# A change to a kernel

A Trainium2 kernel in raw Bass. Each change is traced through the code before it is run; then its result is given, and at the end why.

## The inputs

From the reference program:

~~~python
D_MODEL = 1024
BATCH = 1
SEQ = 256
DEPTH = 1
SSM_WIDTH = D_MODEL // 2
SSM_GROUP = 16
SSM_GROUPS = SSM_WIDTH // SSM_GROUP
SSM_STATE = 64
DT_MIN = 1e-3
DT_MAX = 1e-1
ATTN_HEADS = 8
HEAD_DIM = 64
ATTN_WIDTH = ATTN_HEADS * HEAD_DIM
MOBA_BLOCK = 256
MOBA_TOPK = 3
Q_CHUNK = 64
ROPE_THETA = 500000.0
ROT_DIM = HEAD_DIM // 4
IN_WIDTH = SSM_WIDTH + 3 * ATTN_WIDTH + 2 * D_MODEL
N_EXPERTS = 32
TOP_K = 4
D_FF = D_MODEL
SWIGLU_LIMIT = 7.0
SWIGLU_ALPHA = 1.702
EXPERT_ROWS = 256
RMS_EPS = 1e-5
kernel_name = 'hybrid_s5_moba_moe_block'
_drawn_inputs = setup_inputs
def setup_inputs(seed: int = 0) -> dict:
    key = jax.random.key(seed)
    ks = jax.random.split(key, 32)
    f32 = jnp.float32
    L, D, G, P, C = DEPTH, D_MODEL, SSM_GROUPS, SSM_STATE, SSM_GROUP
    def nrm(k, shape, scale):
        return jax.random.normal(k, shape, f32) * scale
    u01 = jax.random.uniform(ks[8], (L, G), f32)
    return {
        'x': nrm(ks[0], (BATCH, SEQ, D), 1.0),
        'c': nrm(ks[1], (BATCH, D), 1.0),
        'w_ada': nrm(ks[2], (L, D, 6 * D), D ** -0.5),
        'b_ada': nrm(ks[3], (L, 6 * D), 0.01),
        'g_mix': 1.0 + nrm(ks[4], (L, D), 0.01),
        'w_in': nrm(ks[5], (L, D, IN_WIDTH), D ** -0.5),
        'ssm_a_re': -0.5 + nrm(ks[6], (L, G, P), 0.01),
        'ssm_a_im': math.pi * jnp.arange(P, dtype=f32) + nrm(ks[7], (L, G, P), 0.01),
        'ssm_log_dt': math.log(DT_MIN) + u01 * (math.log(DT_MAX) - math.log(DT_MIN)),
        'ssm_b_re': nrm(ks[9], (L, G, P, C), (2 * C) ** -0.5),
        'ssm_b_im': nrm(ks[10], (L, G, P, C), (2 * C) ** -0.5),
        'ssm_c_re': nrm(ks[11], (L, G, C, P), (2 * P) ** -0.5),
        'ssm_c_im': nrm(ks[12], (L, G, C, P), (2 * P) ** -0.5),
        'ssm_d': nrm(ks[13], (L, SSM_WIDTH), 1.0),
        'w_glu': nrm(ks[14], (L, SSM_WIDTH, 2 * D), SSM_WIDTH ** -0.5),
        'w_attn_o': nrm(ks[15], (L, ATTN_WIDTH, D), ATTN_WIDTH ** -0.5),
        'w_out': nrm(ks[16], (L, D, D), D ** -0.5),
        'g_ffn': 1.0 + nrm(ks[17], (L, D), 0.01),
        'w_router': nrm(ks[18], (L, D, N_EXPERTS), D ** -0.5),
        'b_router': nrm(ks[19], (L, N_EXPERTS), 0.01),
        'w_gu': nrm(ks[20], (L, N_EXPERTS, D, 2 * D_FF), D ** -0.5),
        'b_gu': nrm(ks[21], (L, N_EXPERTS, 2 * D_FF), 0.01),
        'w_down': nrm(ks[22], (L, N_EXPERTS, D_FF, D), D_FF ** -0.5),
        'b_down': nrm(ks[23], (L, N_EXPERTS, D), 0.01),
        'g_final': 1.0 + nrm(ks[24], (D,), 0.01),
    }
def setup_inputs(seed=0):
    import zlib
    import numpy as np
    out = dict(_drawn_inputs(seed))
    spreads = {}
    factors = {'g_mix': 6.193,
     'ssm_a_re': 64.0,
     'ssm_log_dt': 20.947,
     'ssm_b_re': 22.472,
     'ssm_b_im': 32.195,
     'ssm_c_re': 25.152,
     'ssm_c_im': 22.018,
     'b_gu': 40.565,
     'b_down': 56.534,
     'g_final': 33.396,
     'ssm_a_im': 5.989,
     'g_ffn': 6.719,
     'b_router': 6.316}
    for name, (base, spread) in spreads.items():
        noise = np.random.default_rng([zlib.crc32(name.encode()), seed]).standard_normal(out[name].shape)
        drawn = base * np.exp(spread * noise) if base else spread * noise
        out[name] = jnp.asarray(drawn.astype(out[name].dtype))
    for name, factor in factors.items():
        out[name] = (out[name] * factor).astype(out[name].dtype)
    return out
~~~

## The kernel

This version passes the check below. Parts that the changes do not touch are left out, as marked.

~~~python
from contextlib import ExitStack
import numpy as np
import concourse.bass as bass
from concourse import mybir
F32 = mybir.dt.float32
I32 = mybir.dt.int32
ALU = mybir.AluOpType
ACT = mybir.ActivationFunctionType
AX = mybir.AxisListType
P = 128
D = 1024
T = 256
TT = T // P
KD = D // P
W = D // 2
# ... lines 16 to 20 left out
CAP = 64
# ... lines 22 to 37 left out
R_C, R_GMIX, R_D, R_ADA, R_WIDE, R_GFFN, R_ALL = 0, 8, 16, 20, 36, 68, 76
RUN = 4
H_COLS, H_SSM, H_ALL = P, P + R_ALL, 2 * P
# ... lines 41 to 60 left out
def head_layout(c, g_mix, ssm_d, b_ada, g_ffn, a_re, a_im, log_dt):
# ... lines 62 to 64 left out
    for at, v in ((R_C, c[0]), (R_GMIX, g_mix[0]), (R_D, ssm_d[0]), (R_ADA, b_ada[0, 0:2 * D])):
        cols[:, at:at + v.shape[0] // P] = v.reshape(-1, P).T
    wide = np.concatenate([b_ada[0, 2 * D:6 * D], g_ffn[0]]).reshape(-1, P, RUN)
# ... lines 68 to 71 left out
def first_layout(w_ada):
    w = w_ada[0, :, 0:2 * D].reshape(KD // 2, 2, P, 2, 2, RUN, P)
# ... lines 74 to 83 left out
def build(nc, x, w_ada, w_in, w_glu, w_attn_o, w_out, w_router, b_router, w_gu, b_gu, w_down, b_down, g_final,
# ... lines 85 to 91 left out
    x_tok = sb("x_tok", [P, TT, D])
    xn_tok = sb("xn_tok", [P, TT, D])
    hT = sb("hT", [P, KD, T])
    cst = sb("cst", [P, C_BIAS + D])
# ... lines 96 to 103 left out
    ident, cols = head[:, 0:P], head[:, H_COLS:H_COLS + R_ALL]
# ... lines 105 to 122 left out
    gaT = xn_tok[:, :, :].rearrange("p i d -> p (i d)").rearrange("p (m t) -> p m t", m=KD)
# ... lines 124 to 126 left out
    gate_mix, gate_ffn = gates[:, 0:D], gates[:, D:D + D // 2]
    tmp = sb("tmp", [P, 2, 512])
# ... lines 129 to 147 left out
    def down_pair(ap, g):
        return ap.rearrange("p (n q) -> p q n", q=4)[:, 2 * g:2 * g + 2, :]
    def rows_of(ap):
        return ap.rearrange("p (q n) -> p q n", q=2)
    def odd_last(ap):
        return ap.rearrange("p (m b) -> p b m", b=RUN)
    def halves(ap):
        return ap.rearrange("p (b m) -> p b m", b=RUN)
    def stored(k):
        return slice(P * (2 * (k % RUN) + k // RUN), P * (2 * (k % RUN) + k // RUN) + P)
    def b_sum(r):
        return tmp[:, r, 0:T].rearrange("p (s c) -> p s c", s=ST)
    b_in = kT.rearrange("p m t -> p (m t)")[:, 0:512].rearrange("p (r s c) -> p r s c", r=2, s=ST)
    work = gbT.rearrange("p m t -> p (m t)")[:, 0:10 * ST].rearrange("p (j s) -> p j s", s=ST)
    sprm = sb("sprm", [P, 5, ST])
    def state(j):
        return sprm[:, j, :] if j < 5 else work[:, j - 5, :]
    blk = z.rearrange("p b r n -> p (b r n)")
    Bblk = blk[:, 0:1024].rearrange("p (r s q c) -> p r s q c", r=2, s=ST, q=2)
    wide = 2048
    phases_at, mixer_at = (zone[:, 4 * wide * j:4 * wide * j + 4 * wide] for j in range(2))
    merged_at = phases_at[:, 2 * wide:3 * wide]
    xpart = zone[:, 16384:19456].bitcast(BF16).rearrange("p (c i d) -> p c i d", c=3, i=TT)
    hg = gates[:, 1536:2048].rearrange("p (f s) -> p f s", f=KD)
# ... lines 172 to 179 stand in the diff
    hotb = ptmp[:, CAP:2 * CAP]
# ... lines 181 to 187 stand in the diff
    wr = probs[:, 0:256].rearrange("p (k e) -> p k e", k=KD)
    rt = probs[:, 256:640].rearrange("p (j i e) -> p j i e", j=6, i=TT)
    lg = probs[:, 640:704].rearrange("p (i e) -> p i e", i=TT)
    brt = probs[:, 704:736]
    shift_row = lg[0:1, 0, :]
    top = probs[:, 736:752].rearrange("p (i n) -> p i n", i=TT)
    rs = probs[:, 752:760].rearrange("p (i n) -> p i n", i=TT)
    chunk = probs[:, 760:768]
    hot = sb("hot", [P, 3, 48])
    posI = sb("posI", [P, TT, COLS])
    slotI = sb("slotI", [P, COLS])
    itab = sb("itab", [1, 48], I32)
    icnt = sb("icnt", [1, 2], I32)
    ps = ctx.enter_context(nc.psum_tensor("ps", [P, 8, 512], F32))
    gfin = [ps[:, b, :] for b in (2, 4)]
    arrived = [sem(f"arrived{s}") for s in range(SLOTS)]
    gu_in = [sem(f"gu_in{s}") for s in range(2 * 4)]
    dn_in = [sem(f"dn_in{s}") for s in range(2)]
    w_used = sem("w_used")
    last_gu_in, last_dn_in, early_dn_in = sem("last_gu_in"), sem("last_dn_in"), sem("early_dn_in")
    last_scaled, last_out = sem("last_scaled"), sem("last_out")
    shift_set = sem("shift_set")
    names = """x_in const_in head_in late_in gfin_in out_stored ones_set cond_set sprm_sb Bblk_set
        BT_up BT_sb c_set phases modrow_sb modT_up mod1_sb sq1 xn1 xT_up
        hD_sb hA_sb proj_sb bu_up scanned xs_set xs_read rotated turned_up turned_sb sc_up negmax expd probs
        probsT_up probsT_sb o_up o_sb mod2_sb row_up row_sb y_skip gelu sig_ga sig_gb sigb_set ya_set
        yb_used merged out_up x1 sq2 xn2 x2T_up h2_sb logit_up top_set ex_set sel_set pos_up pos_sb pos_half rT_up
        rT_sb extra_set cum_up hot_set item_up item_sb hotb_set pick_set hg_up hg_sb gated sig_set
        act_set y_sb pw_up pw_sb pwT_set actT_up actT_sb comb_up comb_add sq3 fin_out
        curve_set angle_set pick_half hg_half up_c gate_s xh_set xr_set xm_set rstd_set
        x_split scale1_set turn turned row_max sqsum2 lnD lnA lnP
        cond_half ada_used Bsum_set mask_set phase_hi scale2_set hgl_up hgl_sb sums_set""".split()
    S = {n: sem(n) for n in names}
    def linker(eng, s):
        count = [0]
        def link(ins):
            count[0] += 1
            ins.then_inc(s, 1)
            eng.wait_ge(s, count[0])
        return link
    def square(eng, link, n, own):
        a, b = ecos[:, own, n // 2:n // 2 + 1], esin[:, own, n // 2:n // 2 + 1]
# ... lines 230 to 263 left out
    PRE = len(order)
    use_order = several("first", 0, 1, 2, 3) + several("in", 0) + several("first", 4, 5, 6, 7) + several("in", 2, 1, *range(3, 16))
    use_order += several("ao", 0, 1) + several("glu", 0, 1, 2, 3) + several("out", 0, 1, 2, 3)
    done = {o: n + 1 for n, o in enumerate(use_order)}
    USED = len(use_order)
    def source(kind, n):
        if kind == "first":
            return first_in[n].rearrange("p (k n) -> p k n", k=2)
        if kind == "ada":
            return ada[:, n % KD:n % KD + 1, 2 * D * (1 + n // KD):2 * D * (2 + n // KD)]
        if kind == "in":
            return win[:, 4 * (n % 2):4 * (n % 2) + 4, W * (n // 2):W * (n // 2) + W]
        if kind == "ao":
            return wao[:, :, W * n:W * n + W]
        if kind == "glu":
            j = (0, 2, 1, 3)[n]
            return glu[:, :, W * j:W * j + W]
        return wo[:, 2 * n:2 * n + 2, :]
    PROJ_BANK = (0, 2, 0, 2, 0, 0, 0, 4)
    TURN_BANK = (2, 0)
    MOD_BANK = {1: 6, 2: 2}
    LAST_BANK = (6, 0)
    GU_PIECES, DN_PIECES = 4, 2
    PASS = GU_PIECES + DN_PIECES
# ... lines 288 to 294 stand in the diff
        return ring[:, at_slot(n), :]
    def four(n):
        return ring[:, n:n + 4, :].rearrange("p s n -> p (s n)")
    gu_slots = [mixer_at, four(0), phases_at, four(8)]
    dn_slots = [four(4)[:, 2 * SLOT * j:2 * SLOT * j + 2 * SLOT] for j in range(2)]
    def gu_slot(par, j):
        return gu_slots[2 * par + j // 2].rearrange("p (k n) -> p k n", k=RUN)[:, 2 * (j % 2):2 * (j % 2) + 2, :]
    def dn_slot(j):
        return dn_slots[j].rearrange("p (k n) -> p k n", k=4)
    def slot(n, k):
        return held(n).rearrange("p (k n) -> p k n", k=k)
    with nc.Block() as block:
        @block.sync
        def _(sp):
            sp.dma_start(head[:, :], head_in[:, :]).then_inc(S["head_in"], 16)
            sp.dma_start(x_tok[:, :, :], x[0].rearrange("(i p) d -> p i d", p=P)).then_inc(S["x_in"], 16)
            def wait_free(n):
                if n >= SLOTS:
                    kind, number = order[n - SLOTS]
                    if kind == "ada":
                        sp.wait_ge(S["ada_used"], number + 1)
                    else:
                        sp.wait_ge(w_used, done[kind, number])
            def load_piece(n):
# ... lines 319 to 321 left out
                sp.dma_start(slot(n, src.shape[1]), src).then_inc(arrived[n % SLOTS], 16)
            def gu_rows(e):
                return w_gu[0, bass.ds(e, 1)].rearrange("e (a p b) n -> p (e a) b n", p=P, b=RUN)
            def dn_rows(e):
                return w_down[0, bass.ds(e, 1)].rearrange("e (h p q) n -> p (e h) q n", h=2, p=P)
            def load_gu(e, par, a):
                sp.dma_start(gu_slots[2 * par + a].rearrange("p (k n) -> p k n", k=RUN), gu_rows(e)[:, a]).then_inc(gu_in[GU_PIECES * par + 2 * a], 16)
            def fine_gu(e, par, j):
                b = 2 * (j % 2)
                sp.dma_start(gu_slot(par, j), gu_rows(e)[:, j // 2, b:b + 2]).then_inc(gu_in[GU_PIECES * par + j], 16)
            def load_dn(e, j):
                sp.dma_start(dn_slot(j), dn_rows(e)[:, j]).then_inc(dn_in[j], 16)
            def gu_row(e, par, j, b, s):
                k = 2 * (j % 2) + b
                sp.dma_start(gu_slot(par, j)[:, b:b + 1, :], gu_rows(e)[:, j // 2, k:k + 1]).then_inc(s, 16)
            def dn_two(e, j, b, s):
                sp.dma_start(dn_slot(j)[:, 2 * b:2 * b + 2, :], dn_rows(e)[:, j, 2 * b:2 * b + 2]).then_inc(s, 16)
            def half_gu(e, j, b):
                gu_row(e, e, j, b, gu_in[GU_PIECES * e + j])
            def half_dn(j, b):
                dn_two(0, j, b, dn_in[j])
            for n in range(place["in", 3] + 1):
                load_piece(n)
            sp.dma_start(cst[:, 0:C_ALL], const[:, :]).then_inc(S["const_in"], 16)
            sp.dma_start(b_in.rearrange("p r s c -> p (r s c)"), b_laid[:, :]).then_inc(S["const_in"], 16)
            sp.dma_start(CT.rearrange("p r m n -> p (r m n)"), c_laid[:, :]).then_inc(S["const_in"], 16)
            for n in range(place["in", 3] + 1, place["glu", 0]):
                load_piece(n)
            sp.wait_ge(S["sc_up"], HEADS // 2)
            half_gu(0, 0, 0)
            for n in range(place["glu", 0], place["ada", 8]):
                load_piece(n)
            sp.wait_ge(S["xs_read"], KW)
            half_gu(0, 1, 0), half_gu(0, 1, 1)
            for n in range(place["ada", 8], place["out", 0]):
                load_piece(n)
            sp.wait_ge(w_used, done["ao", 1])
            half_gu(0, 0, 1)
            for n in range(place["out", 0], PRE):
                load_piece(n)
            for j in range(4):
                wait_free(PRE + j)
                half_gu(0, 2 + j // 2, j % 2)
            for j in range(4):
                wait_free(PRE + 4 + j)
                half_dn(j // 2, j % 2)
            sp.wait_ge(S["merged"], 2)
            half_gu(1, 0, 0), half_gu(1, 0, 1), half_gu(1, 1, 1)
            for j in range(4):
                wait_free(PRE + 8 + j)
                half_gu(1, 2 + j // 2, j % 2)
# ... lines 373 to 380 stand in the diff
                    load_gu(e, par, a)
            def next_dn(i, e, part=range(DN_PIECES)):
                for j in part:
                    sp.wait_ge(w_used, i * PASS + (USED - PASS + GU_PIECES + j + 1))
                    load_dn(e, j)
            def next_fine_gu(e, par, part=range(GU_PIECES)):
                for j in part:
                    sp.wait_ge(w_used, e * PASS + (USED - 2 * PASS + j + 1))
# ... lines 389 to 401 stand in the diff
                next_dn(2 * q, 2 * q)
            with sp.Fori(AHEAD, HALF_AHEAD) as q:
                next_gu(2 * q, 2 * q, 0, (0,))
                next_dn(2 * q - 1, 2 * q - 1)
                next_gu(2 * q, 2 * q, 0, (1,))
                next_gu(2 * q + 1, 2 * q + 1, 1, (0,))
                next_dn(2 * q, 2 * q)
                next_gu(2 * q + 1, 2 * q + 1, 1, (1,))
            with sp.Fori(HALF_AHEAD, COARSE // 2) as q:
                next_dn(2 * q - 1, 2 * q - 1)
                next_gu(2 * q, 2 * q, 0)
                next_dn(2 * q, 2 * q)
                next_gu(2 * q + 1, 2 * q + 1, 1)
            next_dn(COARSE - 1, COARSE - 1)
            next_gu(COARSE, COARSE, 0)
            next_dn(COARSE, COARSE)
            for e in range(COARSE + 1, EXPERTS - 1):
                next_fine_gu(e, e % 2)
                next_dn(e, e)
            z = EXPERTS - 1
            next_fine_gu(z, 1, (0, 1, 2))
            sp.wait_ge(w_used, z * PASS + (USED - 2 * PASS + GU_PIECES))
            gu_row(z, 1, 3, 0, gu_in[GU_PIECES + 3]), gu_row(z, 1, 3, 1, last_gu_in)
            next_dn(z, z, (0,))
            sp.wait_ge(w_used, z * PASS + (USED - PASS + GU_PIECES + DN_PIECES))
            dn_two(z, 1, 0, dn_in[1]), dn_two(z, 1, 1, last_dn_in)
            sp.wait_ge(S["item_sb"], 5)
            count = sp.value_load(icnt[0:1, 0:1], min_val=EXPERTS, max_val=ITEMS)
            with sp.If(count > EXPERTS):
                with sp.Fori(EXPERTS // 2, (ITEMS + 1) // 2) as q:
                    for par in range(2):
                        with sp.If(2 * q + par < count):
                            e = sp.value_load(itab[0:1, bass.ds(2 * q + par, 1)], min_val=0, max_val=EXPERTS - 1)
                            next_gu(2 * q + par, e, par)
                            next_dn(2 * q + par, e)
            for i, h in ((0, 0), (0, 1), (1, 0)):
                own = slice(W * h, W * h + W)
                sp.wait_ge(S["fin_out"], 2 * i + h + 1)
                sp.dma_start(out[0, P * i:P * i + P, own], x_tok[:, i, own]).then_inc(S["out_stored"], 16)
            sp.wait_ge(S["out_stored"], 32 * TT)
        @block.tensor
        def _(pe):
# ... lines 444 to 448 left out
            def warm(n):
                for _ in range(n):
                    mm(ps[:, 7, 0:P], ident, ident, start=True, stop=True, skip_group_check=True)
# ... lines 452 to 454 left out
            def first_products(a):
# ... lines 456 to 462 left out
                last.then_inc(w_used, 1)
            def first_columns(half):
                pe.wait_ge(S["modrow_sb"], half + 1)
                for cb in range(2):
                    last = nc.tensor.transpose(ps[:, 5 + half, P * cb:P * cb + P], first_row[half][:, P * cb:P * cb + P], ident)
                last.then_inc(S["modT_up"], 1)
            def x_columns(ks):
                for k in ks:
                    for i in range(TT):
                        last = nc.tensor.transpose(xT_bank(k)[:, P * i:P * i + P], xn_tok[:, i, P * k:P * k + P], ident)
# ... lines 473 to 484 left out
            def proj(g, h, part=(0, 1, 2, 3), ms=(0, 1, 2, 3)):
# ... lines 486 to 513 left out
                if part[-1] == 3 and ms[-1] == 3:
                    last.then_inc(w_used, 1)
# ... lines 516 to 541 left out
            def b_columns():
                pe.wait_ge(S["mod1_sb"], 2)
                for r in range(2):
                    pe.wait_ge(S["Bblk_set"], 2 * r + 2)
                    for m in range(KW):
                        last = nc.tensor.transpose(ps[:, 6 + r, P * m:P * m + P],
                                                   Bblk[:, r, 4 * m:4 * m + 4].rearrange("p s q c -> p (s q c)"), ident)
                last.then_inc(S["BT_up"], 1)
            def turned_columns(n):
                pe.wait_ge(S["proj_sb"], 2 + n)
                pe.wait_ge(S["rotated"], n + 1)
                for m in range(KW):
                    for i in range(TT):
                        c0 = (m % 2) * T + P * i
                        last = nc.tensor.transpose(ps[:, TURN_BANK[n] + m // 2, c0:c0 + P], (q_tok, k_tok)[n][:, i, P * m:P * m + P], ident)
# ... lines 557 to 574 left out
            def probs_columns(p):
                pe.wait_ge(S["probs"], 4 * p + 4)
                for h in range(2):
                    for j in range(3):
                        last = nc.tensor.transpose(ps[:, HEAD_BANK[h], P * j:P * j + P], prob[:, h, P * j:P * j + P], ident)
# ... lines 580 to 631 left out
            def modulation_columns(n):
                pe.wait_ge(S["modrow_sb"], 2 + n)
                for cb in range(4):
                    last = nc.tensor.transpose(ps[:, MOD_BANK[n], P * cb:P * cb + P], modrow.rearrange("p (n b) -> p b n", b=RUN)[:, cb, :], ident)
                last.then_inc(S["modT_up"], 1)
            def gate_row(n):
                pe.wait_ge(S["mod2_sb"], n + 1)
                for k in range(KD):
                    t = (GT1, GT2)[n] + k
                    rows, bank = (slice(0, P), 6 + k // 4) if n == 0 else (slice(CAP * (k // 4), CAP * (k // 4) + CAP), 7)
                    own = ps[rows, bank, :].rearrange("p (n b) -> p b n", b=RUN)[:, k % RUN]
                    last = mm(own, mod[:, t:t + 1].to_broadcast([P, rows.stop - rows.start]), ident, start=True, stop=True, skip_group_check=True)
                last.then_inc(S["row_up"], 1)
            for n in range(2):
# ... lines 646 to 655 left out
                last.then_inc(w_used, 1)
# ... lines 657 to 659 left out
            for n, b in enumerate((4, 6, 0, 2)):
# ... lines 661 to 673 left out
                last.then_inc(w_used, 1)
# ... lines 675 to 677 left out
            def fill(n):
                mm(ps[:, 7, 0:n], ident, cst[:, 0:n], start=True, stop=True, skip_group_check=True)
# ... lines 680 to 685 left out
            def router_columns(i, ks):
                for k in ks:
                    last = nc.tensor.transpose(x2T_bank(i, k), wide_order(x_tok[:, i, :])[:, k // RUN, k % RUN, :], ident)
                last.then_inc(S["x2T_up"], 1)
            def router(i, ks):
# ... lines 691 to 695 left out
                if ks[-1] == KD - 1:
                    last.then_inc(S["logit_up"], 1)
            def router_shift():
# ... lines 699 to 702 left out
                last.then_inc(S["logit_up"], 1)
            def router_shift_rows():
                pe.wait_ge(shift_set, 1)
                mm(ps[:, 3, 2 * EXPERTS:3 * EXPERTS], ones[0:1, :], shift_row, start=True, stop=True,
                   skip_group_check=True).then_inc(S["logit_up"], 1)
# ... lines 708 to 732 left out
            for h in range(2):
                for n in range(4):
# ... lines 735 to 755 left out
                    if h == 1:
                        last.then_inc(w_used, 1)
# ... lines 758 to 781 left out
            for f in range(KD):
                last = mm(ps[:, 2 + f // 4, CAP * (f % 4):CAP * (f % 4) + CAP], xn_tok[:, 1, stored(f)], pick32,
# ... lines 784 to 799 left out
            def further_items():
                own = slice(3 * EXPERTS, P)
                pe.wait_ge(S["pos_sb"], 2)
                for j, src in enumerate((rt[:, 1], rt[:, 2])):
                    for i in range(TT):
                        last = mm(ps[own, 3, T * j + P * i:T * j + P * i + P], src[:, i, :], ident, start=True, stop=True,
# ... lines 806 to 816 left out
                for i in range(TT):
                    for a in (0, CAP):
                        t = P * i + a
                        mm(ps[a:a + CAP, 4, 16 * i:16 * i + OVER], rowT[:, 0, t:t + CAP], hot[own, 0, EXPERTS:ITEMS], start=True, stop=False,
                           skip_group_check=True)
                        mm(ps[a:a + CAP, 4, 16 * i:16 * i + OVER], ones[own, 0:CAP], hot[own, 1, EXPERTS:ITEMS], start=False, stop=True,
                           skip_group_check=True)
                mm(ps[:, 4, 2 * CAP:2 * CAP + OVER], ones[own, :], hot[own, 1, EXPERTS:ITEMS], start=True, stop=True, skip_group_check=True)
                mm(ps[0:1, 6, 8:8 + ITEMS], cst[:, C_E:C_E + 1], hot[:, 0, 0:ITEMS], start=True, stop=True,
                   skip_group_check=True).then_inc(S["item_up"], 1)
            def positions(i, first):
                if first:
                    pe.wait_ge(S["rT_sb"], 1)
                else:
                    pe.wait_ge(S["pw_sb"], i)
                for h in range(2):
                    last = mm(ps[CAP * h:CAP * h + CAP, 5, :], hotb[3 * EXPERTS:P, :], brow[3 * EXPERTS:P, 0:2 * T],
                              start=True, stop=True, skip_group_check=True)
                last.then_inc(S["pw_up"], 1)
            def combine(i, t):
                if t == 0:
                    pe.wait_ge(S["y_sb"], i)
                    pe.wait_ge(S["pwT_set"], i)
                for h in range(2):
                    pe.wait_ge(S["comb_add"], i * 4 + max(2 * t + h - 1, 0))
                    half = slice(CAP * h, CAP * h + CAP)
                    mm(ps[:, 6 + h, :], pickwT[half, P * t:P * t + P], ysb[half, :], start=True, stop=True).then_inc(S["comb_up"], 1)
            def spread_final():
                pe.wait_ge(S["gfin_in"], 64)
                for r in range(4):
                    own = slice(32 * (r // 2), 32 * (r // 2) + 1)
                    mm(gfin[r // 2][:, T * (r % 2):T * (r % 2) + T], ones[own, :], gfin_row[r], start=True, stop=True, skip_group_check=True)
            def item(i, par, turn, first=False, last_expert=False, odd=FINE_GU, early=False):
                if first:
                    pe.wait_ge(S["hgl_sb"], 1)
                else:
                    pe.wait_ge(S["hotb_set"], i + 1)
                    gate_up_biases()
                    pe.wait_ge(S["hg_sb"], i + 1)
                for j in range(GU_PIECES):
                    if first and j == 1:
                        expert_counts()
                    if first and j == 2:
                        pe.wait_ge(S["hg_sb"], 1)
                    if first and j == 3:
                        further_items()
                    pe.wait_ge(gu_in[GU_PIECES * par + j], odd if j % 2 else turn * 16 + 16)
                    w = gu_slot(par, j)
                    for kk in range(2):
                        if last_expert and j == GU_PIECES - 1 and kk == 1:
                            pe.wait_ge(last_gu_in, 16)
                        for b in range(2):
                            for h in range(2):
                                last = mm(ps[CAP * h:CAP * h + CAP, b, :], hg[:, 2 * j + kk, :],
                                          w[:, kk, D * b + 512 * h:D * b + 512 * h + 512],
                                          start=False, stop=(j == GU_PIECES - 1 and kk == 1), skip_group_check=True)
                    last.then_inc(w_used, 1)
                    if j == 1 and not first:
                        combine(i, 0)
                if not first:
                    combine(i, 1)
                if last_expert:
                    spread_final()
                else:
                    pe.wait_ge(S["pick_set"], i + 2)
                    if first:
                        pe.wait_ge(S["x_split"], TT)
                    gather()
                if first:
                    pe.wait_ge(S["rT_sb"], 1)
                else:
                    pe.wait_ge(S["y_sb"], i)
                own = slice(2 * EXPERTS, 3 * EXPERTS)
                for h in range(2):
                    last = mm(ps[CAP * h:CAP * h + CAP, 3, :], hotb[own, :], brow[own, 512 * h:512 * h + 512],
                              start=True, stop=False, skip_group_check=True)
                if first:
                    last.then_inc(S["comb_up"], 2 * TT)
                positions(i, first)
# ... lines 896 to 902 stand in the diff
                    pe.wait_ge(dn_in[j], i * 16 + 32)
                    w = dn_slot(j)
# ... lines 905 to 913 stand in the diff
                            last = mm(ps[CAP * h:CAP * h + CAP, 3, :], actT[:, q, j, :], row[:, 512 * h:512 * h + 512],
                                      start=False, stop=(j == DN_PIECES - 1 and q == 3), skip_group_check=True)
                    last.then_inc(w_used, 1)
            item(0, 0, 1, first=True, odd=32)
            gate_row(1)
# ... lines 919 to 926 stand in the diff
            count = pe.value_load(icnt[0:1, 0:1], min_val=EXPERTS, max_val=ITEMS)
            for e in range(COARSE + 1, EXPERTS):
                item(e, e % 2, (e + 1) // 2 + 1 - e % 2, last_expert=(e == EXPERTS - 1), odd=FINE_GU + 16 * ((e - COARSE + 1) // 2))
            with pe.If(count > EXPERTS):
                pe.wait_ge(S["pick_set"], EXPERTS + 1)
                gather()
                with pe.Fori(EXPERTS // 2, (ITEMS + 1) // 2) as q:
                    for par in range(2):
                        with pe.If(2 * q + par < count):
                            item(2 * q + par, par, q + 1)
                pe.wait_ge(S["hg_sb"], count + 1)
                spread_final()
            pe.wait_ge(S["y_sb"], count)
            pe.wait_ge(S["pwT_set"], count)
            pe.wait_ge(S["comb_add"], count * 4)
            for t in range(TT):
                for h in range(2):
                    half = slice(CAP * h, CAP * h + CAP)
                    mm(ps[:, LAST_BANK[t] + h, :], pickwT[half, P * t:P * t + P], ysb[half, :], start=True, stop=True).then_inc(S["comb_up"], 1)
        @block.scalar
        def _(act):
            link = linker(act, S["lnA"])
            act.wait_ge(S["lnD"], 1)
            link(nc.scalar.activation(stat[:, 1, :], stat[:, 3, :], ACT.Exp))
# ... lines 951 to 962 left out
            nc.scalar.activation(stat[:, 1, :], stat[:, 0, :], ACT.Sqrt, bias=stat[:, 3, 0:1], scale=1.0 / D).then_inc(S["sq1"], 1)
            def first_row_copy(half):
                act.wait_ge(w_used, done["first", 4 * half + 3])
# ... lines 966 to 977 left out
            def projected(g, dst):
                b = PROJ_BANK[g]
                act.wait_ge(w_used, done["in", 2 * g + 1])
# ... lines 981 to 1026 left out
            for j in range(2):
                act.dma_start(brow[EXPERTS * j:EXPERTS * j + EXPERTS, :], b_gu[0, :, D * j:D * j + D]).then_inc(S["late_in"], 16)
# ... lines 1029 to 1039 left out
            def sigmoid_b(h):
                act.wait_ge(w_used, done["glu", 2 * h + 1])
# ... lines 1042 to 1048 left out
            nc.scalar.copy(gate_mix, ps[:, 6:8, :].rearrange("p b n -> p (b n)")).then_inc(S["row_sb"], 1)
# ... lines 1050 to 1054 left out
            nc.scalar.activation(stat[:, 1, 0:1], stat[:, 0, 0:1], ACT.Sqrt, bias=stat[:, 3, 0:1], scale=1.0 / D).then_inc(S["sq2"], 1)
# ... lines 1056 to 1060 left out
            nc.scalar.copy(xpart[:, 1, 0], xn_tok[:, 0, :]).then_inc(S["xm_set"], 1)
# ... lines 1062 to 1064 left out
            nc.scalar.activation(mx[:, 0, 2:3], mx[:, 0, 0:1], ACT.Identity, bias=stat[:, 3, 0:1], scale=1.0 / D).then_inc(S["sqsum2"], 1)
# ... lines 1066 to 1072 left out
            nc.scalar.activation(stat[:, 1, 1:2], mx[:, 0, 1:2], ACT.Sqrt, bias=mx[:, 0, 2:3], scale=1.0 / D).then_inc(S["sq2"], 1)
            act.wait_ge(S["rstd_set"], 2)
            nc.scalar.activation(halves(xn_tok[:, 1, :]), odd_last(x_tok[:, 1, :]), ACT.Copy, scale=stat[:, 2, 1:2]).then_inc(S["sq2"], 1)
            act.wait_ge(S["sq2"], 3)
            nc.scalar.copy(xpart[:, 0, 1], xn_tok[:, 1, :]).then_inc(S["xh_set"], 1)
# ... lines 1078 to 1081 left out
            nc.scalar.copy(xpart[:, 1, 1], xn_tok[:, 1, :]).then_inc(S["xm_set"], 1)
# ... lines 1083 to 1087 left out
            def item(i, first=False):
                for g in range(2):
                    pair = slice(2 * P * g, 2 * P * g + 2 * P)
                    act.wait_ge(S["gated"], i * 2 + (g + 1))
                    nc.scalar.activation(sig[:, pair], gate[:, pair], ACT.Sigmoid, scale=ALPHA).then_inc(S["sig_set"], 1)
                for j in range(2):
                    act.wait_ge(S["actT_up"], i * 2 + (j + 1))
                    nc.scalar.copy(actT[:, 2 * j:2 * j + 2].rearrange("p j h s -> p (j h s)"),
                                   ps[:, j, 0:T]).then_inc(S["actT_sb"], 1)
                act.wait_ge(S["pw_up"], i + 1)
                if first:
                    act.wait_ge(S["x_split"], TT)
                else:
                    act.wait_ge(S["pwT_set"], i)
                nc.scalar.copy(poswt, ps[:, 5, :]).then_inc(S["pw_sb"], 1)
            item(0, first=True)
            act.wait_ge(S["row_up"], 4)
            nc.scalar.copy(gate_ffn, ps[:, 7, :]).then_inc(S["row_sb"], 1)
            with act.Fori(1, EXPERTS) as i:
                item(i)
            act.wait_ge(S["item_sb"], 5)
            count = act.value_load(icnt[0:1, 0:1], min_val=EXPERTS, max_val=ITEMS)
            with act.If(count > EXPERTS):
                with act.Fori(EXPERTS, ITEMS) as i:
                    with act.If(i < count):
                        item(i)
            nc.scalar.activation(stat[:, 1, :], stat[:, 3, :], ACT.Sqrt).then_inc(S["sq3"], 1)
            act.wait_ge(S["sq3"], 1)
            for i in range(TT):
                act.wait_ge(S["comb_add"], count * 4 + (2 * i + 2))
                nc.scalar.activation(late[:, D * i:D * i + D], x_tok[:, i, :], ACT.Square, accum_out=mx[:, i, 0:1]).then_inc(S["sqsum2"], 1)
                act.wait_ge(S["sqsum2"], 4 + i + 1)
                nc.scalar.activation(stat[:, 1, i:i + 1], mx[:, i, 0:1], ACT.Sqrt, bias=stat[:, 3, 0:1], scale=1.0 / D).then_inc(S["sq3"], 1)
            act.wait_ge(last_scaled, 2)
            nc.scalar.activation(x_tok[:, 1, W:D], ysb, ACT.Copy, scale=stat[:, 2, 1:2]).then_inc(last_out, 1)
            act.wait_ge(last_out, 1)
            act.dma_start(out[0, P:T, W:D], x_tok[:, 1, W:D]).then_inc(S["out_stored"], 16)
        @block.gpsimd
        def _(pool):
# ... lines 1127 to 1140 left out
            pool.wait_ge(w_used, done["first", 7])
            nc.gpsimd.tensor_copy(identb, ident).then_inc(S["mask_set"], 1)
# ... lines 1143 to 1160 left out
        def _(dve):
# ... lines 1162 to 1200 left out
            def normalized():
                dve.wait_ge(S["sq1"], 1)
                link(V.reciprocal(stat[:, 2, :], stat[:, 1, :]))
                for i in range(TT):
                    V.tensor_scalar(xn_tok[:, i, :], x_tok[:, i, :], stat[:, 2, i:i + 1], None, ALU.mult).then_inc(S["xn1"], 1)
# ... lines 1206 to 1230 left out
            def level(n):
                square(V, link, n, LOW)
                double(V, link, n, LOW, (tmp[:, 0], tmp[:, 1]) if n < T // 2 else (ptmp, probs))
# ... lines 1234 to 1239 left out
            double(V, link, 8, LOW, (tmp[:, 0], tmp[:, 1]))
# ... lines 1241 to 1245 left out
            double(V, link, T // 4, LOW, (tmp[:, 0], tmp[:, 1]))
# ... lines 1247 to 1249 left out
            t0, t1 = (tmp[:, j, T:2 * T].rearrange("p (s c) -> p s c", s=ST) for j in range(2))
# ... lines 1251 to 1255 left out
            def rotary(n):
                heads = (q_tok, k_tok)[n].rearrange("p i (h d) -> p i h d", d=HD)[:, :, :, 0:2 * HALF]
                t = tmp[:, 0, 0:TT * HEADS * 2 * HALF].rearrange("p (i h e) -> p i h e", i=TT, h=HEADS)
# ... lines 1259 to 1273 left out
            def recurrence(j):
# ... lines 1275 to 1277 left out
                t0, t1 = (tmp[:, r, :].rearrange("p (s t) -> p s t", s=2) for r in range(2))
# ... lines 1279 to 1322 left out
            def ada_part(a):
# ... lines 1324 to 1328 left out
                elif a == KD:
                    dve.wait_ge(w_used, done["in", 15])
# ... lines 1331 to 1347 left out
            def attended(h):
                dve.wait_ge(S["sig_gb"], 1)
                dve.wait_ge(w_used, done["ao", h])
# ... lines 1351 to 1377 left out
            dve.wait_ge(S["logit_up"], 1)
# ... lines 1379 to 1384 left out
            def add_rows_of(i, n, width, banks):
                part = slice(n, n + width)
                scr = xn_tok[:, i, part]
                link(V.tensor_tensor(scr, banks, gate_mix[:, part], ALU.mult))
# ... lines 1389 to 1394 left out
            def chosen(i):
                dve.wait_ge(S["logit_up"], i + 3)
# ... lines 1397 to 1418 left out
            add_rows_of(0, 0, D, ps[:, 4:6, :].rearrange("p b n -> p (b n)"))
            dve.wait_ge(S["logit_up"], 2)
# ... lines 1421 to 1429 left out
            V.scalar_tensor_tensor(halves(xn_tok[:, 0, :]), odd_last(x_tok[:, 0, :]), stat[:, 2, 0:1], halves(xpart[:, 0, 0]),
# ... lines 1431 to 1434 left out
            V.tensor_tensor(xpart[:, 2, 0], xn_tok[:, 0, :], xpart[:, 1, 0], ALU.subtract).then_inc(S["x_split"], 1)
            dve.wait_ge(w_used, USED)
# ... lines 1437 to 1460 left out
            V.tensor_tensor(xn_tok[:, 1, :], xn_tok[:, 1, :], xpart[:, 0, 1], ALU.subtract).then_inc(S["xr_set"], 1)
# ... lines 1462 to 1475 left out
            V.tensor_tensor(xpart[:, 2, 1], xn_tok[:, 1, :], xpart[:, 1, 1], ALU.subtract).then_inc(S["x_split"], 1)
# ... lines 1477 to 1501 left out
                                       ALU.is_equal, ALU.mult).then_inc(S["pwT_set"], 1)
            def scaled_rows(i):
                dve.wait_ge(w_used, i * PASS + USED)
                V.tensor_tensor(ysb, ps[:, 3, :], gate_ffn, ALU.mult).then_inc(S["y_sb"], 1)
            def add_rows(i, t, bank=6):
                for h in range(2):
                    dve.wait_ge(S["comb_up"], i * 4 + (2 * t + h + 1))
                    V.tensor_tensor(x_tok[:, t, 512 * h:512 * h + 512], x_tok[:, t, 512 * h:512 * h + 512], ps[:, bank + h, :],
                                    ALU.add).then_inc(S["comb_add"], 1)
            def item(i, first=False, last_expert=False):
                dve.wait_ge(S["hg_up"], i + 1)
                choose(i + 1)
                if not first:
                    weights_of(i - 1, i)
                    scaled_rows(i)
                    dve.wait_ge(S["comb_add"], i * 4)
                    add_rows(i, 0)
                dve.wait_ge(w_used, i * PASS + (USED + GU_PIECES))
                pair = [slice(2 * P * g, 2 * P * g + 2 * P) for g in range(2)]
                for g in range(2):
                    V.tensor_scalar(rows_of(gate[:, pair[g]]), down_pair(ps[:, 0, :], g), LIMIT, None, ALU.min).then_inc(S["gated"], 1)
                for g in range(2):
                    V.tensor_scalar(rows_of(up[:, pair[g]]), down_pair(ps[:, 1, :], g), LIMIT, -LIMIT, ALU.min, ALU.max).then_inc(S["up_c"], 1)
                    dve.wait_ge(S["sig_set"], i * 2 + (g + 1))
# ... lines 1526 to 1532 stand in the diff
                    add_rows(i, 1)
                if not last_expert:
                    modulated(i + 2)
                dve.wait_ge(S["actT_up"], i * 2 + 2)
                expert_of(i + 1)
            item(0, first=True)
            dve.wait_ge(S["item_up"], 1)
            V.tensor_copy(posI[:, :, EXPERTS:ITEMS], ps[:, 4, 0:TT * 16].rearrange("p (i n) -> p i n", i=TT)[:, :, 0:OVER]).then_inc(S["item_sb"], 1)
            V.tensor_copy(slotI[:, 0:EXPERTS], cst[:, C_SL:C_SL + 1].to_broadcast([P, EXPERTS])).then_inc(S["item_sb"], 1)
            V.tensor_scalar(slotI[:, EXPERTS:ITEMS], ps[:, 4, 2 * CAP:2 * CAP + OVER], -1.0, cst[:, C_SL:C_SL + 1], ALU.mult, ALU.add).then_inc(S["item_sb"], 1)
            V.tensor_copy(itab[:, 0:ITEMS], ps[0:1, 6, 8:8 + ITEMS]).then_inc(S["item_sb"], 1)
            V.tensor_scalar(icnt[:, 0:1], ps[0:1, 6, 2:3], float(EXPERTS), None, ALU.add).then_inc(S["item_sb"], 1)
            dve.wait_ge(S["item_sb"], 5)
            dve.wait_ge(S["row_sb"], 2)
            with dve.Fori(1, EXPERTS - 1) as i:
                item(i)
            item(EXPERTS - 1, last_expert=True)
            count = dve.value_load(icnt[0:1, 0:1], min_val=EXPERTS, max_val=ITEMS)
            with dve.If(count > EXPERTS):
                modulated(EXPERTS + 1)
                with dve.Fori(EXPERTS, ITEMS) as i:
                    with dve.If(i < count):
                        item(i)
            weights_of(count - 1, count)
# ... lines 1557 to 1560 left out
            V.tensor_tensor(ysb, x_tok[:, 1, W:D], gfin[1], ALU.mult).then_inc(last_scaled, 1)
# ... lines 1562 to 1572 left out
def kernel(**inputs):
# ... lines 1574 to 1583 left out
    out = nc.dram_tensor("out_0", (1, T, D), F32, kind="ExternalOutput").ap()
# ... lines 1585 to 1587 left out
~~~

## The check

Each version is built for the chip and then run in the instruction-level simulator with its race detector on. The run must end, and the outputs must be finite and agree with the reference within bounds. A version can fail by a data race, a semaphore race, a deadlock, NaN or inf, wrong values, a read of memory that it has not written, or a refusal by the build. The simulator fills memory that was never written with NaN and refuses most reads of bytes that still belong to an earlier tile.

## Change 1, to the kernel above

~~~diff
--- before.py
+++ after.py
@@ -172,8 +172,9 @@
     modrow = gates[:, 1536:2048]
     ada_sum = {1: merged_at, 2: hT.rearrange("p k t -> p (k t)")}
     late = hT.rearrange("p k t -> p (k t)")
-    gate, up, sig, act_ = (late[:, 512 * j:512 * j + 512] for j in range(4))
+    gate, up = (late[:, 512 * j:512 * j + 512] for j in range(2))
     squares = tmp.rearrange("p r n -> p (r n)")
+    sig = tmp[:, 0, :]
     actT = tmp[:, 0, :].rearrange("p (j h s) -> p j h s", j=4, h=2)
     ysb = tmp[:, 1, :]
     pick = ptmp[:, 0:TT * CAP // 2].bitcast(BF16).rearrange("p (i s) -> p i s", i=TT)
@@ -181,7 +182,7 @@
     pick32 = ptmp[:, 2 * CAP:3 * CAP]
     wr2 = ptmp[:, 256:512].rearrange("p (k e) -> p k e", k=KD)
     gfin_row = [a[32 * h:32 * h + 1, :] for h in range(2) for a in (xn_tok[:, 1, 3 * T:4 * T], condb[:, :, :].rearrange("p k n -> p (k n)"))]
-    early_rows = [gate_mix, xn_tok[:, 0, :]]
+    early_rows = [gate_mix, xn_tok[:, 0, :], late[:, D:2 * D]]
     poswt, pickwT = xn_tok[:, 1, 0:2 * T], xn_tok[:, 1, 2 * T:3 * T]
     brow = cst[:, C_BIAS:C_BIAS + D]
     rowT = brow[3 * EXPERTS:P, 0:2 * T].rearrange("p (j t) -> p j t", j=2)
@@ -288,7 +289,7 @@
     FINE, AHEAD, HALF_AHEAD, COARSE = 5, 6, 10, 28
     FINE_GU = 16 * 4
     WARM = (12, 5, 5, 2)
-    EARLY = 4
+    EARLY = 6
     def at_slot(n):
         return (n - PRE) % SLOTS
     def held(n):
@@ -373,8 +374,10 @@
             half_gu(1, 1, 0)
             sp.wait_ge(S["x1"], 3)
             sp.wait_ge(S["x_split"], 1)
-            for b in range(2):
-                sp.dma_start(early_rows[b], dn_rows(EARLY)[:, 1, 2 + b]).then_inc(early_dn_in, 16)
+            for b in range(3):
+                if b == 2:
+                    sp.wait_ge(S["logit_up"], 4)
+                sp.dma_start(early_rows[b], dn_rows(EARLY)[:, 1, 1 + b]).then_inc(early_dn_in, 16)
             def next_gu(i, e, par, part=(0, 1)):
                 for a in part:
                     sp.wait_ge(w_used, i * PASS + (USED - 2 * PASS + 2 * a + 2))
@@ -389,13 +392,14 @@
                     fine_gu(e, par, j)
             for e in range(1, FINE):
                 next_fine_gu(e + 1, (e + 1) % 2)
-                if e == EARLY:
-                    next_dn(e, e, (0,))
-                    sp.wait_ge(w_used, e * PASS + (USED - PASS + GU_PIECES + DN_PIECES))
-                    dn_two(e, 1, 0, dn_in[1])
-                else:
-                    next_dn(e, e)
-            with sp.Fori(FINE // 2 + 1, AHEAD) as q:
+                next_dn(e, e)
+            next_gu(EARLY, EARLY, 0)
+            next_dn(FINE, FINE)
+            next_gu(EARLY + 1, EARLY + 1, 1)
+            next_dn(EARLY, EARLY, (0,))
+            sp.wait_ge(w_used, EARLY * PASS + (USED - PASS + GU_PIECES + DN_PIECES))
+            sp.dma_start(dn_slot(1)[:, 0:1, :], dn_rows(EARLY)[:, 1, 0:1]).then_inc(dn_in[1], 16)
+            with sp.Fori(EARLY // 2 + 1, AHEAD) as q:
                 next_gu(2 * q, 2 * q, 0)
                 next_dn(2 * q - 1, 2 * q - 1)
                 next_gu(2 * q + 1, 2 * q + 1, 1)
@@ -896,7 +900,7 @@
                 for j in range(4):
                     if j % 2 == 0:
                         pe.wait_ge(S["act_set"], i * 2 + (j // 2 + 1))
-                    last = nc.tensor.transpose(ps[:, j // 2, P * (j % 2):P * (j % 2) + P], act_[:, P * j:P * j + P], ident)
+                    last = nc.tensor.transpose(ps[:, j // 2, P * (j % 2):P * (j % 2) + P], up[:, P * j:P * j + P], ident)
                     if j % 2 == 1:
                         last.then_inc(S["actT_up"], 1)
                 for j in range(DN_PIECES):
@@ -905,9 +909,9 @@
                     for q in range(4):
                         if last_expert and j == DN_PIECES - 1 and q == 2:
                             pe.wait_ge(last_dn_in, 16)
-                        if early and j == DN_PIECES - 1 and q == 2:
-                            pe.wait_ge(early_dn_in, 32)
-                        row = early_rows[q - 2] if early and j == DN_PIECES - 1 and q >= 2 else w[:, q]
+                        if early and j == DN_PIECES - 1 and q == 1:
+                            pe.wait_ge(early_dn_in, 48)
+                        row = early_rows[q - 1] if early and j == DN_PIECES - 1 and q >= 1 else w[:, q]
                         if j == 0 and q % 2 == 0:
                             pe.wait_ge(S["actT_sb"], i * 2 + (q // 2 + 1))
                         for h in range(2):
@@ -919,8 +923,10 @@
             item_table()
             for q in range(FINE // 2):
                 item(2 * q + 1, 1, q + 1, odd=q * 16 + 32)
-                item(2 * q + 2, 0, q + 2, odd=q * 16 + 48, early=(2 * q + 2 == EARLY))
-            with pe.Fori(FINE // 2, COARSE // 2) as q:
+                item(2 * q + 2, 0, q + 2, odd=q * 16 + 48)
+            item(FINE, 1, EARLY // 2)
+            item(EARLY, 0, EARLY // 2 + 1, early=True)
+            with pe.Fori(EARLY // 2, COARSE // 2) as q:
                 item(2 * q + 1, 1, q + 1)
                 item(2 * q + 2, 0, q + 2)
             pe.wait_ge(S["item_sb"], 5)
@@ -1526,7 +1532,7 @@
                     V.tensor_tensor(gate[:, pair[g]], gate[:, pair[g]], sig[:, pair[g]], ALU.mult).then_inc(S["gate_s"], 1)
                     dve.wait_ge(S["gate_s"], i * 2 + (g + 1))
                     dve.wait_ge(S["up_c"], i * 2 + (g + 1))
-                    V.scalar_tensor_tensor(act_[:, pair[g]], up[:, pair[g]], 1.0, gate[:, pair[g]], ALU.add, ALU.mult).then_inc(S["act_set"], 1)
+                    V.scalar_tensor_tensor(up[:, pair[g]], up[:, pair[g]], 1.0, gate[:, pair[g]], ALU.add, ALU.mult).then_inc(S["act_set"], 1)
                 if first:
                     dve.engine_nop().then_inc(S["comb_add"], 2 * TT)
                 else:
~~~

### Trace

1. Hunks in order.
- Views: `act_` goes. `sig` moves from `late[:, 1024:1536]` to `tmp[:, 0, :]`, the bytes of `actT`.
- `early_rows` gains `late[:, D:2 * D]`, where `sig` and `act_` used to be.
- `EARLY` goes from 4 to 6.
- SP, early loads: three rows on `early_dn_in`, the third behind `S["logit_up"]` 4.
- SP, expert loads: the loop to `FINE` is plain, then hand-written loads for experts 5, 6 and 7, then `Fori(4, 6)`.
- PE transposes read `up`. Early rows serve q = 1..3 behind 48. Items 5 and 6 are unrolled and the loop starts at 3.
- DVE writes the product into `up` in place.

2. Does `sig` collide with `actT` inside one item? `actT[:, 0:2]` is columns 0:256 of `tmp[:, 0]` and `actT[:, 2:4]` is 256:512, matching sig pairs 0 and 1. ACT writes sig pair g after `gated`. DVE reads it in `V.tensor_tensor(gate..., sig...)`, increments `gate_s`, waits for it, then increments `act_set`. PE waits for `act_set` i*2+1 before transposes j = 0, 1 and then increments `actT_up`; ACT waits for that before the copy into columns 0:256. Pair 1 goes through `act_set` i*2+2 and `actT_up` i*2+2. Each overwrite follows its read through semaphores, and the ACT write after its own earlier write runs through the same chain.

3. Can `sig` of item i+1 overwrite `actT` of item i while the down matmuls read it? ACT waits for `gated` (i+1)*2+1. DVE produces it after `dve.wait_ge(w_used, i * PASS + (USED + GU_PIECES))`; for item 1 that is USED+10. Item 0's down pieces bring `w_used` to USED+6, so they precede it. The Trainium skill's TensorE page says matmuls complete in program order, so the later count covers the earlier reads.

4. Who else holds `tmp[:, 0]` when item 0 writes `sig`? The printed users include the scan and rotary temporaries, `b_sum`, and `squares`. The activations that could write `squares` sit in left-out lines. Item 0's `gated` comes after DVE's whole routing stage, and the old kernel already used these bytes for `actT` in the same item. The newly exposed interval is only from `gated` to `actT_up`, whose printed DVE lines touch gate, up and sig alone. `ysb` is `tmp[:, 1, :]`, disjoint.

5. Is `up` safe in place? `up_c` is awaited before the `scalar_tensor_tensor`, and input and output have the same pattern, so no element is read after a shifted write. PE reads `up[:, P*j : P*j+P]`: j = 0, 1 are pair 0 and j = 2, 3 pair 1, matching `act_set`. Item i+1 clips into `up` only after `w_used` i*PASS+USED+10, beyond item i's transposes. In item i the clip of pair 1 touches columns 256:512 while PE may read 0:256, so there is no overlap.

6. Is `late[:, D:2*D]`, the upper half of `hT`, free when the third row lands? `logit_up` is incremented by `router` (once per token tile), `router_shift` and `router_shift_rows`: four in all, all on PE. DVE's waits 1, 2, then i+3 agree. At 4 every router product is complete, and with it the reads of any operands in `hT`. `ada_sum[2]` is also `hT`; PE reads it in `modulation_products(2)`, issued before the shift product, so its consumption precedes too. The writers of `hT` for the router are in left-out lines. After that, the printed accesses to this half are the PE reads in item 6 and the final `Square` into `late[:, D * i:D * i + D]`, which follows `comb_add` count*4+4. `gate` and `up` stop at column 1024.

7. Can the new SP wait for `logit_up` 4 block what PE needs? All weights through expert 1 have been issued by then. The next load, `next_fine_gu(2, 0)`, waits for USED+1, which is item 0's first piece, after the router. No cycle arises.

8. Do the early rows survive until item 6? `gate_mix` is `gates[:, 0:1024]`; `gate_ffn` is 1024:1536 and `hg` 1536:2048. `poswt`, `pickwT` and the first gather use `xn_tok[:, 1]`, not tile 0. No printed line rewrites either one during items 1 to 6.

9. Do row indices match? SP loads row q = 1+b into `early_rows[b]`; PE uses `early_rows[q - 1]` for q = 1, 2, 3. Row 0 goes to `dn_slot(1)[:, 0:1, :]` from `dn_rows(6)[:, 1, 0:1]`, both [128, 1, 1024]. Three DMAs of 16 meet the wait for 48, the full sum, so no partial count suffices.

10. Gate/up counts.
- Parity 0: expert 0 leaves 32 in all four, experts 2 and 4 give 48 and 64. Expert 6, coarse, brings the even ones to 80 and leaves the odd ones at 64. `item(EARLY, 0, EARLY // 2 + 1)` waits for 4*16+16 = 80 and 64.
- Parity 1: expert 1 gives 32, experts 3 and 5 give 48 and 64. `item(FINE, 1, EARLY // 2)` waits for 3*16+16 = 64 and the default 64.
- Item 7 comes with q = 3: 80 on the even ones, matching `next_gu(7, 7, 1)`.
- The PE loop 3..13 covers items 7 to 28, then 29 onward.

11. Down counts: expert 0 gives 32, each later expert 16. Item 6 wants 128 on both: 32+6*16 = 128, with the single row supplying `dn_in[1]`. Its slot wait is USED+30+6, item 5's last down piece, so the slot is free.

12. SP order: `next_gu(6)` needs item 4's pieces (USED+26, USED+28), loaded at e = 3. `next_dn(5)` needs item 4's down, loaded at e = 4. `next_gu(7)` needs item 5's pieces, also from e = 4. `next_dn(6, (0,))` needs item 5's down, just issued. `Fori(4, 6)` then loads gu 8, dn 7, gu 9, dn 8 up to gu 11, dn 10, and `Fori(6, 10)` starts at gu 12 and dn 11. None is skipped or repeated.

13. Weighing: every printed count, alias and order closes. The riskiest new access is the third early row over `hT`, closed by `sp.wait_ge(S["logit_up"], 4)` as far as printed lines show; a left-out late reader of `hT` or user of `tmp` remains possible and would show as a race. The forecast is a pass.

Verdict before the run: it passes the check (chance of passing: 85 in 100).

### Result

The version passed the check. It also gave the right result on a Trainium2 chip.

## Why change 1 passed

A near version failed with a data race:

~~~text
PsumBankConflict: PSUM bank conflict (core 0): DVE READ(ps) and the earlier Activation WRITE(ps) both use PSUM bank 4, partitions 0-31, and nothing orders them: the earlier instruction is Activation instruction #107 and engine DVE is only synchronized with Activation instructions through #106.
Prior Instruction I-3814 : ACT Activation wait:S[gated]>=2 out=[dt.float32@ps_set+2304:[[4096, 128], [1, 256]]] in=[dt.float32@hT_set+256:[[2048, 128], [1, 256]], 0, 1.702, 0] func=ActivationFunctionType.Sigmoid  update:S[sig_set]++1
[cut]
~~~

From that version to this one:

~~~diff
--- before.py
+++ after.py
@@ -175,4 +175,5 @@
     gate, up = (late[:, 512 * j:512 * j + 512] for j in range(2))
     squares = tmp.rearrange("p r n -> p (r n)")
+    sig = tmp[:, 0, :]
     actT = tmp[:, 0, :].rearrange("p (j h s) -> p j h s", j=4, h=2)
     ysb = tmp[:, 1, :]
@@ -201,5 +202,4 @@
     ps = ctx.enter_context(nc.psum_tensor("ps", [P, 8, 512], F32))
     gfin = [ps[:, b, :] for b in (2, 4)]
-    sig = ps[:, 4, :]
     arrived = [sem(f"arrived{s}") for s in range(SLOTS)]
     gu_in = [sem(f"gu_in{s}") for s in range(2 * 4)]
@@ -846,7 +846,7 @@
                     half = slice(CAP * h, CAP * h + CAP)
                     mm(ps[:, 6 + h, :], pickwT[half, P * t:P * t + P], ysb[half, :], start=True, stop=True).then_inc(S["comb_up"], 1)
-            def spread_final(rows=range(4)):
+            def spread_final():
                 pe.wait_ge(S["gfin_in"], 64)
-                for r in rows:
+                for r in range(4):
                     own = slice(32 * (r // 2), 32 * (r // 2) + 1)
                     mm(gfin[r // 2][:, T * (r % 2):T * (r % 2) + T], ones[own, :], gfin_row[r], start=True, stop=True, skip_group_check=True)
@@ -881,5 +881,5 @@
                     combine(i, 1)
                 if last_expert:
-                    spread_final((0, 1))
+                    spread_final()
                 else:
                     pe.wait_ge(S["pick_set"], i + 2)
@@ -904,6 +904,4 @@
                     if j % 2 == 1:
                         last.then_inc(S["actT_up"], 1)
-                if last_expert:
-                    spread_final((2, 3))
                 for j in range(DN_PIECES):
                     pe.wait_ge(dn_in[j], i * 16 + 32)
~~~

The place most likely to break is the new home of `sig`. DVE waits for `sig_set` at `i * 2 + (g + 1)`, so for pair 0 it may multiply while ACT, released by `gated` 2, writes pair 1.

The near version had `sig = ps[:, 4, :]`. The message's ACT instruction #107 waits `S[gated]>=2`, reads `hT_set+256` (gate pair 1) and writes `ps_set+2304`, which is 4*512+256, pair 1 of bank 4. DVE is ordered only through #106, likely the pair 0 sigmoid. The DVE reader is not named; likely it is the `gate`-times-`sig` multiply of pair 0. The columns are disjoint, but the bank and quadrant are shared. The Trainium skill's PSUM page makes any two engines on one bank and quadrant a collision, reads and disjoint columns included; the message agrees.

`sig = tmp[:, 0, :]` is SBUF, so that rule does not apply: columns 0:256 and 256:512 are separate bytes. The bytes shared with `actT` are ordered by `act_set`, `actT_up` and DVE's `w_used` wait. The chip run of this version also passed.

The trace in hindsight. Steps 2 and 3 decide it: they order `sig` against `actT`. Step 2 never names the pair the near version broke on, DVE reading pair 0 beside ACT writing pair 1.

Step 7 is false: "All weights through expert 1 have been issued by then". Expert 1's down pieces come later, from `next_dn(e, e)` at e = 1; only its gate/up pieces are issued. Its no-cycle finding stands.

Step 4 is false: "touch gate, up and sig alone". The clips also read `ps[:, 0, :]` and `ps[:, 1, :]`, and `modulated(i + 2)` is called there, its body left out.

Steps 4, 6 and 8 rested partly on left-out lines; the pass shows no detected fault there. The recounted loads and waits hold, 80, 64, 128 and USED+36 among them.

To carry over. When a scratch tile written in pieces by one engine and read in pieces by another is placed in PSUM or moved out of it, check order per bank and quadrant in PSUM, and per byte in SBUF, with the next piece's write beside the current piece's read.
